# A change to a kernel

A Trainium2 kernel in raw Bass. Each change is traced through the code before it is run; then its result is given, and at the end why.

## The inputs

From the reference program:

~~~python
D_MODEL = 1024
BATCH = 1
SEQ = 256
DEPTH = 1
EPS = 1e-5
NEG_INF = -1e30
A_HEADS = 8
A_HEAD_DIM = 64
A_WIDTH = A_HEADS * A_HEAD_DIM
A_PATTERNS = ((128, 1), (512, 4), (2048, 16))
A_QBLOCK = 64
B_HEADS = 8
B_NOPE = 64
B_ROPE = 32
B_V = 64
B_WIDTH = B_HEADS * B_V
Q_LORA = 256
KV_LORA = 128
ROPE_THETA = 10000.0
B_QBLOCK = 128
OFF_QA = 0
OFF_KA = OFF_QA + A_WIDTH
OFF_VA = OFF_KA + A_WIDTH
OFF_CQ = OFF_VA + A_WIDTH
OFF_CKV = OFF_CQ + Q_LORA
OFF_KR = OFF_CKV + KV_LORA
OFF_GA = OFF_KR + B_ROPE
OFF_GB = OFF_GA + D_MODEL
IN_COLS = OFF_GB + D_MODEL
N_EXPERTS = 32
TOP_K = 4
D_EXPERT = D_MODEL
SWIGLU_LIMIT = 7.0
SWIGLU_ALPHA = 1.702
MOE_BLOCK = 256
kernel_name = "hybrid_dilated_mla_moe_encoder"
_drawn_inputs = setup_inputs
def setup_inputs(seed: int = 0) -> dict:
    key = jax.random.key(seed)
    ks = jax.random.split(key, 20)
    n = jax.random.normal
    f = jnp.float32
    return {
        "x": n(ks[0], (BATCH, SEQ, D_MODEL), f),
        "norm1_g": 1.0 + 0.02 * n(ks[1], (DEPTH, D_MODEL), f),
        "w_in": n(ks[2], (DEPTH, D_MODEL, IN_COLS), f) * D_MODEL ** -0.5,
        "q_a_norm_g": 1.0 + 0.02 * n(ks[3], (DEPTH, Q_LORA), f),
        "kv_a_norm_g": 1.0 + 0.02 * n(ks[4], (DEPTH, KV_LORA), f),
        "w_uq": n(ks[5], (DEPTH, Q_LORA, B_HEADS, B_NOPE + B_ROPE), f) * Q_LORA ** -0.5,
        "w_uk": n(ks[6], (DEPTH, KV_LORA, B_HEADS, B_NOPE), f) * KV_LORA ** -0.5,
        "w_uv": n(ks[7], (DEPTH, KV_LORA, B_HEADS, B_V), f) * KV_LORA ** -0.5,
        "w_a_out": n(ks[8], (DEPTH, A_WIDTH, D_MODEL), f) * A_WIDTH ** -0.5,
        "w_b_out": n(ks[9], (DEPTH, B_WIDTH, D_MODEL), f) * B_WIDTH ** -0.5,
        "w_o": n(ks[10], (DEPTH, D_MODEL, D_MODEL), f) * D_MODEL ** -0.5,
        "norm2_g": 1.0 + 0.02 * n(ks[11], (DEPTH, D_MODEL), f),
        "w_router": n(ks[12], (DEPTH, D_MODEL, N_EXPERTS), f) * D_MODEL ** -0.5,
        "b_router": 0.01 * n(ks[13], (DEPTH, N_EXPERTS), f),
        "w_gate_up": n(ks[14], (DEPTH, N_EXPERTS, D_MODEL, 2 * D_EXPERT), f) * D_MODEL ** -0.5,
        "b_gate_up": 0.02 * n(ks[15], (DEPTH, N_EXPERTS, 2 * D_EXPERT), f),
        "w_down": n(ks[16], (DEPTH, N_EXPERTS, D_EXPERT, D_MODEL), f) * D_EXPERT ** -0.5,
        "b_down": 0.02 * n(ks[17], (DEPTH, N_EXPERTS, D_MODEL), f),
        "final_g": 1.0 + 0.02 * n(ks[18], (D_MODEL,), f),
    }
def setup_inputs(seed=0):
    import zlib
    import numpy as np
    out = dict(_drawn_inputs(seed))
    spreads = {}
    factors = {'q_a_norm_g': 8.0,
     'kv_a_norm_g': 5.21,
     'b_gate_up': 5.153,
     'b_down': 24.136,
     'final_g': 24.584,
     'norm2_g': 3.252,
     'b_router': 4.075}
    for name, (base, spread) in spreads.items():
        noise = np.random.default_rng([zlib.crc32(name.encode()), seed]).standard_normal(out[name].shape)
        drawn = base * np.exp(spread * noise) if base else spread * noise
        out[name] = __import__('jax').numpy.asarray(drawn.astype(out[name].dtype))
    for name, factor in factors.items():
        out[name] = (out[name] * factor).astype(out[name].dtype)
    return out
~~~

## The kernel

This version passes the check below. Parts that the changes do not touch are left out, as marked.

~~~python
import math
from contextlib import ExitStack
import numpy as np
import concourse.bass as bass
from concourse import mybir
F32 = mybir.dt.float32
I32 = mybir.dt.int32
ALU = mybir.AluOpType
ACT = mybir.ActivationFunctionType
AX_X = mybir.AxisListType.X
P = 128
D = 1024
SEQ = 256
TT = SEQ // P
KT = D // P
EPS = 1e-5
HEADS = 8
HD = 64
AW = HEADS * HD
NOPE, ROPE = 64, 32
# ... lines 21 to 29 left out
BIG = 3e38
E = 32
TOP = 4
F = D
LIMIT, ALPHA = 7.0, 1.702
CAP = 64
ROUNDS = SEQ // CAP
BANK = 512
# ... lines 38 to 49 left out
def constants():
    p = np.arange(P)
    ident = np.eye(P)
# ... lines 53 to 60 left out
    before = (p[:, None] < p[None, :]).astype(np.float32)
    ones = np.ones((P, P))
    fold = np.tile(np.eye(E), (P // E, 1))
# ... lines 64 to 74 left out
def build(nc, x, norm1_g, w_in, q_a_norm_g, kv_a_norm_g, w_uq, w_uk, w_uv, w_a_out, w_b_out, w_o,
          norm2_g, w_router, b_router, w_gate_up, b_gate_up, w_down, b_down, final_g, table, out):
# ... lines 77 to 79 left out
    with ExitStack() as ctx:
        def sb(name, shape, dt=F32):
            return ctx.enter_context(nc.sbuf_tensor(name, shape, dt))
        def sem(name):
            return ctx.enter_context(nc.semaphore(name))
        ring = sb("ring", [P, RING, SLOT])
        xrow = sb("xrow", [P, TT, D])
        const = sb("const", [P, fixed_width])
# ... lines 88 to 93 stand in the diff
        sums = sb("sums", [P, 16])
        warm = sb("warm", [P, 2])
        soft = sb("soft", [P, 2, 8])
        logits = sb("logits", [P, TT, E + TOP])
        struck = sb("struck", [P, TT, E + TOP])
        best = sb("best", [P, TT, 8])
        strike = sb("strike", [P, TT, 8])
        chosen = sb("chosen", [P, TT, E])
        expo = sb("expo", [P, TT, E])
        routing = sb("routing", [P, TT, 2 * E])
        places = sb("places", [P, TT, ROUNDS * E])
        over = sb("over", [1, ROUNDS * E + 1], I32)
        areas = {"h": 2048, "a": 4096, "g": 4096 + TT * ROPE, "s": 3072, "o": 2048, "t": 2 * (SEQ + P)}
        arena = {n: sb(f"area_{n}", [P, w]) for n, w in areas.items()}
        def view(area, at, *shape):
            n = int(np.prod(shape))
            v = arena[area][:, at:at + n]
            if len(shape) == 2:
                v = v.rearrange("p (a b) -> p a b", a=shape[0])
            if len(shape) == 3:
                v = v.rearrange("p (a b c) -> p a b c", a=shape[0], b=shape[1])
            return v
        hT = view("h", 0, KT, SEQ)
        xs = view("a", 0, TT, D)
        qmT = view("a", 0, HEADS, SEQ)
        kT = view("a", 2048, HEADS // 2, SEQ)
        va = view("a", 3072, TT, AW)
        qTb = view("a", 0, HEADS, SEQ)
        kTb = view("a", 2048, HEADS, SEQ)
        qb = xrow[:, :, 0:HEADS * QK_B]
        kcat = view("g", 0, TT, HEADS, QK_B)
        cn = view("g", 1536, TT, Q_RANK + KV_RANK)
        cT = view("g", 2304, 3, SEQ)
        rope_a = view("g", 3072, TT, HEADS, ROPE)
        rope_b = view("g", 3584, TT, HEADS, ROPE)
        kr = view("g", 4096, TT, ROPE)
        gateT = view("g", 0, 2 * KT, SEQ)
        vb = view("s", 0, TT, AW)
        probs = view("s", 1024, 2, TT, SEQ)
        probsT = view("s", 2048, 2, TT, SEQ)
        oT = view("o", 0, HEADS, SEQ)
# ... lines 135 to 143 stand in the diff
        actT = view("g", 3584, BANK)
        gf = view("s", 0, D)
# ... lines 146 to 153 stand in the diff
        log_count = arena["t"][:, SEQ + P:2 * (SEQ + P)]
        def cst(name):
            a, n = place[name]
            return const[:, a:a + n]
        ident = cst("ident")
        cos2 = cst("cos").rearrange("p (t n) -> p t n", t=TT)
        sin2 = cst("sin").rearrange("p (t n) -> p t n", t=TT)
# ... lines 161 to 166 stand in the diff
        loaded = [sem(f"slot_loaded{s}") for s in range(RING)]
        freed = sem("ring_freed")
        squares, power, ms = sem("squares"), sem("power"), sem("mean_squares")
        xs_ready, hT_ps, hT_v, hT_a = sem("xs_ready"), sem("hT_ps"), sem("hT_vector"), sem("hT_scalar")
        zeroed, cleared = sem("zeroed"), sem("cleared")
        lat_sq, cn_ready, kr_ready = sem("latent_squares"), sem("cn_ready"), sem("kr_ready")
        q_ready, k_ready = sem("q_ready"), sem("k_ready")
        cT_ps, cT_ready = sem("cT_ps"), sem("cT_ready")
        va_ready = sem("va_ready")
        uq_half, qb_ready, kvb_ready = sem("uq_half"), sem("qb_ready"), sem("kvb_ready")
        roped, rope_step = sem("roped"), sem("rope_step")
        s_done, max_ready, dve_step = sem("scores_done"), sem("max_ready"), sem("dve_step")
        exp_done, probs_ready = sem("exp_done"), sem("probs_ready")
        pT_ps, pT_ready, pv_done, o_ready = sem("probsT_ps"), sem("probsT_ready"), sem("pv_done"), sem("o_ready")
        bT_ps, bq_ready, bk_ready = sem("bT_ps"), sem("bq_ready"), sem("bk_ready")
        gz_ready, gates_on = sem("gate_z_ready"), sem("gates_on")
# ... lines 183 to 195 stand in the diff
        v_up, v_cl, v_sig, v_act, v_aTd, v_aT, v_yd, v_y = (sem("over_" + n) for n in (
            "up_done", "clamped", "sig", "act", "actT_done", "actT", "y_done", "y"))
        v_cl2, v_raised = sem("over_clamped_up"), sem("over_raised")
        total, fin_sq, fin_ready, s_out = sem("total"), sem("fin_squares"), sem("fin_ready"), sem("stored")
        x_rows = x[0].rearrange("(t p) d -> p t d", p=P)
        out_rows = out[0].rearrange("(t p) d -> p t d", p=P)
# ... lines 202 to 215 left out
        def _(sp):
# ... lines 217 to 235 left out
            for t in range(TT):
                sp.dma_start(xrow[:, t:t + 1, :], x_rows[:, t:t + 1, :]).then_inc(s_x[t], 16)
# ... lines 238 to 256 left out
            with sp.If(any_over > 0):
                done = sp.alloc_register("over_done_sp")
                sp.reg_mov(done, 0)
                with sp.Fori(1, ROUNDS) as r:
                    with sp.Fori(0, E) as e:
                        need = sp.value_load(over[0:1, bass.ds(r * E + e, 1)])
                        with sp.If(need > 0):
# ... lines 264 to 266 left out
                            sp.wait_ge(scattered, k + 1)
                            for j in range(UP_SLOTS):
                                sp.dma_start(ring[:, j:j + 1, :], up_rows[:, bass.ds(row + j, 1), :]).then_inc(v_loaded, 16)
                            for j in range(DOWN_SLOTS):
                                sp.dma_start(slot(UP_SLOTS + j, 2, D), down_rows[:, bass.ds(row + 2 * j, 2), :]).then_inc(v_loaded, 16)
# ... lines 272 to 275 left out
        def _(pool):
# ... lines 277 to 279 left out
            pool.tensor_tensor(sums[:, 2:4], sums[:, 2:4], eps[:, 0:2], ALU.pow).then_inc(power, 1)
            pool.wait_ge(hT_ps, 4)
            pool.memset(qmT, 0.0).then_inc(cleared, 1)
            pool.wait_ge(ms, 2)
            pool.tensor_tensor(sums[:, 8:12], sums[:, 8:12], eps[:, 0:4], ALU.pow).then_inc(power, 1)
            steps = 0
            def turn(rows, a, b, heads):
                nonlocal steps
                half = ROPE // 2
                if heads:
                    c, s = (t.unsqueeze(2).to_broadcast([P, TT, HEADS, ROPE]) for t in (cos2, sin2))
                else:
                    c, s = cos2, sin2
                pool.tensor_tensor(a, rows, c, ALU.mult).then_inc(rope_step, 1)
                pool.tensor_tensor(b, rows, s, ALU.mult).then_inc(rope_step, 1)
                steps += 2
                pool.wait_ge(rope_step, steps)
                if heads:
                    pool.tensor_tensor(rows[:, :, :, 0:half], a[:, :, :, 0:half], b[:, :, :, half:ROPE], ALU.add)
                    return pool.tensor_tensor(rows[:, :, :, half:ROPE], a[:, :, :, half:ROPE], b[:, :, :, 0:half], ALU.add)
                pool.tensor_tensor(rows[:, :, 0:half], a[:, :, 0:half], b[:, :, half:ROPE], ALU.add)
                return pool.tensor_tensor(rows[:, :, half:ROPE], a[:, :, half:ROPE], b[:, :, 0:half], ALU.add)
            pool.wait_ge(kr_ready, 1)
            turn(kr, kr_c[:, :, :], kr_b[:, :, :], False).then_inc(rope_step, 1)
            steps += 1
            pool.wait_ge(rope_step, steps)
            pool.tensor_copy(kcat[:, :, :, NOPE:QK_B], kr.unsqueeze(2).to_broadcast([P, TT, HEADS, ROPE])).then_inc(roped, 1)
# ... lines 307 to 326 stand in the diff
            with nc.allow_non_contiguous_dma(reason="norm weights as columns, 1.4k words"):
# ... lines 328 to 333 stand in the diff
            for t in range(TT):
                act.wait_ge(s_x[t], 16)
                act.activation(arena["h"][:, t * D:(t + 1) * D], xrow[:, t, :], ACT.Square, accum_out=sums[:, t:t + 1]).then_inc(squares, 1)
            act.wait_ge(s_small, 48)
            act.wait_ge(squares, TT)
            for j in (2, 3):
                act.wait_ge(hT_ps, j + 1)
                for k in range(2):
                    last = act.activation(hT[:, 2 * j + k, :], ps[:, j, k * SEQ:(k + 1) * SEQ], ACT.Copy,
                                          scale=g1[:, 2 * j + k:2 * j + k + 1])
                last.then_inc(hT_a, 1)
            for t in range(TT):
                act.wait_ge(freed, through("latent"))
                act.activation(cn[:, t, 0:Q_RANK], ps[:, 4 + t, 0:Q_RANK], ACT.Square, accum_out=sums[:, 4 + t:5 + t])
                act.activation(cn[:, t, Q_RANK:], ps[:, 4 + t, Q_RANK:Q_RANK + KV_RANK], ACT.Square,
                               accum_out=sums[:, 6 + t:7 + t]).then_inc(lat_sq, 1)
# ... lines 350 to 354 left out
            def exps(k):
                act.wait_ge(max_ready, k + 1)
                for t in range(TT):
                    src, scale = (probs[:, k % 2, t, :], 1.0) if k < HEADS else (ps[:, k % 2, t * SEQ:(t + 1) * SEQ], SCALE_B)
                    last = act.activation(probs[:, k % 2, t, :], src, ACT.Exp, bias=soft[:, k % 2, t:t + 1], scale=scale,
                                          accum_out=soft[:, k % 2, 2 + t:3 + t])
                last.then_inc(exp_done, 1)
            def take_probsT(k):
                act.wait_ge(pT_ps, k + 1)
                act.activation(probsT[:, k % 2], ps[:, 2 + k % 2, :].rearrange("p (a b) -> p a b", a=TT), ACT.Copy).then_inc(pT_ready, 1)
# ... lines 365 to 370 left out
            for k in range(HEADS):
# ... lines 372 to 374 left out
                if k in (2, 3):
# ... lines 376 to 378 left out
                    act.activation(qb[:, t, 5 * QK_B:], ps[:, 7, 0:3 * QK_B], ACT.Copy).then_inc(qb_ready, 1)
                if k in (4, 5):
                    act.wait_ge(freed, through(("uk", "uv")[k - 4]))
                    for t in range(TT):
                        if k == 4:
                            last = act.activation(kcat[:, t, :, 0:NOPE], ps[:, 6 + t, :].rearrange("p (h e) -> p h e", h=HEADS), ACT.Copy)
                        else:
                            last = act.activation(vb[:, t, :], ps[:, 6 + t, :], ACT.Copy)
                    last.then_inc(kvb_ready, 1)
            for p in range(HEADS // 2):
                act.wait_ge(bT_ps, 2 * p + 1)
                act.activation(qTb[0:QK_B, 2 * p:2 * p + 2, :], ps[0:QK_B, 4 + (2 * p) % 4, :].rearrange("p (a b) -> p a b", a=2),
                               ACT.Copy).then_inc(bq_ready, 1)
            act.wait_ge(bT_ps, HEADS)
            act.dma_start(xrow[:, :, :], x_rows).then_inc(s_xagain, 16)
            exps(HEADS)
            exps(HEADS + 1)
            for k in range(HEADS, 2 * HEADS):
                take_probsT(k)
                if k + 2 < 2 * HEADS:
# ... lines 399 to 423 stand in the diff
            def take_mix(dst):
                return act.activation(dst, ps[:, MIX, :], ACT.Copy)
            act.wait_ge(gathered, 1)
# ... lines 427 to 432 stand in the diff
                    act.wait_ge(gathered, e + 2)
                    take_mix(x_e).then_inc(xe_ready, 1)
                    act.wait_ge(xT_done, e + 2)
                    take_mix(xT_e[:, (u + 1) % 2]).then_inc(xT_ready, 1)
                    act.wait_ge(gT_done, e + 1)
                    take_mix(gatedT[:, u % 2].rearrange("p a b -> p (a b)")).then_inc(gT_ready, 1)
# ... lines 439 to 441 left out
                    act.activation(y_e, ps[:, Y, :], ACT.Copy).then_inc(y_ready, 1)
            act.wait_ge(over_ready, 1)
            any_over = act.value_load(over[0:1, ROUNDS * E:ROUNDS * E + 1])
            with act.If(any_over > 0):
                done = act.alloc_register("over_done_act")
                act.reg_mov(done, 0)
                with act.Fori(1, ROUNDS) as r:
                    with act.Fori(0, E) as e:
                        need = act.value_load(over[0:1, bass.ds(r * E + e, 1)])
                        with act.If(need > 0):
# ... lines 452 to 457 left out
                            take_mix(gatedT[:, 0].rearrange("p a b -> p (a b)")).then_inc(v_gT, 1)
                            act.wait_ge(v_cl, k + 1)
                            act.activation(sig, gate_c, ACT.Sigmoid, scale=ALPHA).then_inc(v_sig, 1)
                            act.wait_ge(v_yd, k + 1)
                            act.activation(y_e, ps[:, Y, :], ACT.Copy).then_inc(v_y, 1)
                            act.reg_add(done, done, 1)
# ... lines 464 to 475 stand in the diff
            def step_wait():
                dve.wait_ge(dve_step, step[0])
            def stepped(ins):
                ins.then_inc(dve_step, 1)
                step[0] += 1
            dve.wait_ge(squares, TT)
            dve.tensor_scalar(sums[:, 2:4], sums[:, 0:2], 1.0 / D, EPS, ALU.mult, ALU.add).then_inc(ms, 1)
            dve.wait_ge(power, 1)
            for t in range(TT):
                dve.wait_ge(s_x[t], 16)
                dve.tensor_scalar(xs[:, t, :], xrow[:, t, :], sums[:, 2 + t:3 + t], None, ALU.mult).then_inc(xs_ready, 1)
            dve.wait_ge(s_small, 48)
            for j in (0, 1):
                dve.wait_ge(hT_ps, j + 1)
                dve.tensor_tensor(hT[:, 2 * j:2 * j + 2, :], ps[:, j, :].rearrange("p (a b) -> p a b", a=2),
                                  g1[:, 2 * j:2 * j + 2].unsqueeze(2).to_broadcast([P, 2, SEQ]), ALU.mult).then_inc(hT_v, 1)
            dve.wait_ge(lat_sq, TT)
            stepped(dve.tensor_scalar(sums[:, 8:10], sums[:, 4:6], 1.0 / Q_RANK, EPS, ALU.mult, ALU.add))
            dve.tensor_scalar(sums[:, 10:12], sums[:, 6:8], 1.0 / KV_RANK, EPS, ALU.mult, ALU.add).then_inc(ms, 1)
# ... lines 495 to 503 left out
            dve.wait_ge(cleared, 1)
# ... lines 505 to 512 left out
            dve.tensor_scalar(cT[:, 2, :], ps[:, 7, 0:SEQ], gkv[:, 0:1], None, ALU.mult).then_inc(cT_ready, 1)
            def maxes(k):
# ... lines 515 to 529 left out
                step_wait()
                dve.tensor_scalar(soft[:, b, 0:2], soft[:, b, 6:8], -1.0 if k < HEADS else -SCALE_B, None, ALU.mult).then_inc(max_ready, 1)
            def norms(k):
# ... lines 533 to 535 left out
                step_wait()
# ... lines 537 to 539 left out
            def take_o(p):
                dve.wait_ge(pv_done, p + 1)
# ... lines 542 to 559 left out
                dve.tensor_copy(kTb[0:QK_B, 2 * p:2 * p + 2, :], ps[0:QK_B, 4 + (2 * p + 1) % 4, :].rearrange("p (a b) -> p a b", a=2)).then_inc(bk_ready, 1)
            maxes(HEADS)
            maxes(HEADS + 1)
# ... lines 563 to 568 stand in the diff
                    norms(k + 2)
                if k > HEADS and k % 2 == 0:
                    take_o(k // 2 - 1)
# ... lines 572 to 574 left out
            for d in range(KT):
                dve.wait_ge(ab_done, d + 1)
                dve.wait_ge(gates_on, d % 4 + 1)
                stepped(dve.tensor_tensor(gateT[:, d:d + KT + 1:KT, :], gateT[:, d:d + KT + 1:KT, :],
                                          ps[:, d % 4, :].rearrange("p (a b) -> p a b", a=2), ALU.mult))
# ... lines 580 to 623 stand in the diff
                stepped(dve.tensor_scalar(places[:, :, r * E:(r + 1) * E], struck[:, :, 0:E], -float(1 + CAP * r), None, ALU.add))
            step_wait()
            def build_picks(b, je):
                for t in range(TT):
                    last = dve.tensor_scalar(pick[:, b, t, :], slots[:, 0:CAP], places[:, t, bass.ds(je, 1)], None, ALU.is_equal)
                return last
            def build_gated(b, e, je):
                for t in range(TT):
                    dve.tensor_scalar(gated[:, b, t, :], slots, places[:, t, bass.ds(je, 1)], routing[:, t, bass.ds(e, 1)],
                                      ALU.is_equal, ALU.mult)
                return dve.tensor_copy(expert_row[:, b, :], ident[:, bass.ds(e, 1)].to_broadcast([P, CAP]))
# ... lines 635 to 641 left out
            stepped(dve.tensor_tensor(expo[:, :, :], expo[:, :, :], chosen[:, :, :], ALU.mult))
            step_wait()
            stepped(dve.tensor_reduce(sums[:, 4:6], expo[:, :, :], AX_X, ALU.add))
            step_wait()
            stepped(dve.reciprocal(sums[:, 6:8], sums[:, 4:6]))
            step_wait()
            for t in range(TT):
# ... lines 649 to 663 stand in the diff
                    dve.wait_ge(up_done, e + 1)
                    clamp_gate().then_inc(clamped, 1)
# ... lines 666 to 668 left out
                    dve.scalar_tensor_tensor(out=up_c, in0=up_c, scalar=1.0, in1=gate_c, op0=ALU.add, op1=ALU.mult).then_inc(raised, 1)
                    dve.wait_ge(raised, e + 1)
                    dve.wait_ge(sig_ready, e + 1)
                    dve.tensor_tensor(act_v, up_c, sig, ALU.mult).then_inc(act_ready, 1)
                    dve.wait_ge(actT_done, e + 1)
# ... lines 674 to 683 stand in the diff
                    with dve.Fori(0, E) as e:
                        need = dve.value_load(over[0:1, bass.ds(r * E + e, 1)])
                        with dve.If(need > 0):
                            k = dve.snap(done)
                            build_picks(0, r * E + e)
                            build_gated(0, e, r * E + e).then_inc(v_pick, 1)
# ... lines 690 to 694 left out
                            dve.scalar_tensor_tensor(out=up_c, in0=up_c, scalar=1.0, in1=gate_c, op0=ALU.add, op1=ALU.mult).then_inc(v_raised, 1)
                            dve.wait_ge(v_raised, k + 1)
                            dve.wait_ge(v_sig, k + 1)
                            dve.tensor_tensor(act_v, up_c, sig, ALU.mult).then_inc(v_act, 1)
                            dve.wait_ge(v_aTd, k + 1)
                            dve.tensor_copy(actT, ps[:, MIX, :]).then_inc(v_aT, 1)
                            dve.wait_ge(scattered, k + 2)
                            dve.reg_add(done, done, 1)
# ... lines 703 to 716 stand in the diff
                pe.wait_ge(loaded[n % RING], 16 * (n // RING + 1))
            pe.wait_ge(s_const, 16)
            pe.wait_ge(xs_ready, TT)
            for j in range(4):
                for k in range(2):
                    for t in range(TT):
                        a = (2 * j + k) * P
                        last = pe.transpose(ps[:, j, k * SEQ + t * P:k * SEQ + (t + 1) * P], xs[:, t, a:a + P], ident)
# ... lines 725 to 727 left out
            for k in range(KT):
# ... lines 729 to 731 left out
                for t in range(TT):
                    last = pe.matmul(ps[:, 4 + t, 0:LATENT], hT[:, k, t * P:(t + 1) * P], w[:, k % 4, :], start=k == 0, stop=k == KT - 1)
# ... lines 734 to 767 left out
            def attend(p):
# ... lines 769 to 777 left out
                last.then_inc(pv_done, 1)
# ... lines 779 to 849 left out
            for d in range(KT):
# ... lines 851 to 857 left out
                for m in range(2):
                    w = slot(FIRST["out"] + d // 4 * 2 + m, 4, BANK)
# ... lines 860 to 862 left out
                    if m == 0 and d % 4 == 3:
                        last.then_inc(freed, 1)
# ... lines 865 to 870 stand in the diff
                        arrived(FIRST["wo"] + k // 2)
                    if t == 0:
                        pe.wait_ge(merged, k + 1)
                    w = slot(FIRST["wo"] + k // 2, 2, D)
                    for n in range(2):
                        last = pe.matmul(ps[:, 4 + 2 * t + n, :], gateT[:, k, t * P:(t + 1) * P], w[:, k % 2, n * BANK:(n + 1) * BANK],
                                         start=k == 0, stop=k == KT - 1)
                    if t == 0 and k == 0:
                        last.then_inc(freed, 1)
                    if t == 0 and k == KT - 1:
# ... lines 881 to 910 stand in the diff
                        last = pe.matmul(ps[n * CAP:(n + 1) * CAP, MIX, :], pick[:, b, t, :], h2[:, t, n * BANK:(n + 1) * BANK],
                                         start=t == 0, stop=t == TT - 1)
                return last
            def turn(rows):
# ... lines 915 to 924 stand in the diff
                return rows[:, a:a + CAP]
            def up_tile(b, k, w):
                for bank in (GATE, UP):
                    for n in range(2):
                        a = (bank - GATE) * F + n * BANK
                        last = pe.matmul(ps[n * CAP:(n + 1) * CAP, bank, :], lhs(xT_e[:, b], k), w[:, a:a + BANK],
                                         start=k == 0, stop=False, skip_group_check=True)
                return last
            def up_biases(b):
                for bank in (GATE, UP):
                    for n in range(2):
                        a = (bank - GATE) * F + n * BANK
                        last = pe.matmul(ps[n * CAP:(n + 1) * CAP, bank, :], expert_row[:, b, :], up_bias[:, a:a + BANK],
                                         start=False, stop=True, skip_group_check=True)
                return last
            def down_tile(k, w):
                for n in range(2):
# ... lines 942 to 968 stand in the diff
                    e = i * UNROLL + u
                    b = u % 2
# ... lines 971 to 974 left out
                    for k in range(KT):
# ... lines 976 to 983 left out
                        if k == 5:
                            pe.wait_ge(xT_ready, e + 2)
                            pe.wait_ge(gated_ready, e + 1)
                            turn_gated(b).then_inc(gT_done, 1)
                    up_biases(b).then_inc(up_done, 1)
                    pe.wait_ge(y_ready, e + 1)
                    scatter(1 - b)
# ... lines 991 to 994 left out
                    for j in range(DOWN_SLOTS):
                        n = use(UP_SLOTS + j)
                        w = slot(n, 2, D)
                        down_tile(2 * j, w[:, 0, :])
# ... lines 999 to 1005 stand in the diff
                done = pe.alloc_register("over_done_pe")
                pe.reg_mov(done, 0)
                with pe.Fori(1, ROUNDS) as r:
                    with pe.Fori(0, E) as e:
                        need = pe.value_load(over[0:1, bass.ds(r * E + e, 1)])
                        with pe.If(need > 0):
# ... lines 1012 to 1017 left out
                            turn_gated(0).then_inc(v_gTd, 1)
                            pe.wait_ge(v_loaded, k * (16 * PER_EXPERT) + 16 * PER_EXPERT)
                            for j in range(KT):
# ... lines 1021 to 1030 left out
                            scatter(0).then_inc(scattered, 1)
# ... lines 1032 to 1052 left out
~~~

## The check

Each version is built for the chip and then run in the instruction-level simulator with its race detector on. The run must end, and the outputs must be finite and agree with the reference within bounds. A version can fail by a data race, a semaphore race, a deadlock, NaN or inf, wrong values, a read of memory that it has not written, or a refusal by the build. The simulator fills memory that was never written with NaN and refuses most reads of bytes that still belong to an earlier tile.

## Change 1, to the kernel above

~~~diff
--- before.py
+++ after.py
@@ -88,6 +88,7 @@
         g1 = sb("g1", [P, KT])
         gq = sb("gq", [P, Q_RANK // P])
         gkv = sb("gkv", [P, 1])
+        g2_col = sb("g2_col", [P, KT])
         router_w = sb("router_w", [P, KT, E])
         router_b = sb("router_b", [P, E])
         eps = sb("eps", [P, 8])
@@ -135,9 +136,8 @@
         kr_b, kr_c = sb("kr_b", [P, TT, ROPE]), sb("kr_c", [P, TT, ROPE])
         h2 = view("h", 0, TT, D)
         up_bias = view("a", 0, 2 * F)
-        down_bias = view("a", 2048, D)
-        g2 = view("a", 3072, D)
-        h2T = view("g", 0, KT, SEQ)
+        g2 = view("a", 2048, D)
+        x2T = view("g", 2048, KT, SEQ)
         gate_c, up_c, sig, act_v = (view("g", 512 * n, BANK) for n in range(4))
         x_e = view("g", 2048, BANK)
         xT_e = view("g", 2560, 2, BANK)
@@ -146,8 +146,7 @@
         y_e = view("s", 1024, BANK)
         pick = view("s", 1536, 2, TT, CAP)
         expert_row = view("s", 1792, 2, CAP)
-        routT = view("s", 1920, SEQ)
-        part_rows = view("s", 2176, SEQ)
+        part_rows = view("s", 1920, TT, P)
         gated = view("o", 0, 2, TT, 4 * CAP)
         gatedT = view("o", 1024, 2, 4, P)
         dist = arena["t"][:, 0:SEQ + P]
@@ -161,6 +160,7 @@
         slots, before, ones, fold = (cst(n) for n in ("slots", "before", "ones", "fold"))
         ps = ctx.enter_context(nc.psum_tensor("ps", [P, 8, BANK], F32))
         GATE, UP, Y, MIX = 4, 5, 6, 7
+        s_g2c = sem("g2_col_loaded")
         s_x, s_const, s_tab, s_small, s_mid = (sem("x_loaded0"), sem("x_loaded1")), sem("const_loaded"), sem("table_loaded"), sem("small_loaded"), sem("mid_loaded")
         s_xagain = sem("x_again")
         s_bias = sem("bias_loaded")
@@ -183,13 +183,16 @@
         ab_done, merged = sem("ab_done"), sem("merged")
         wo_half = sem("wo_half")
         x2_ready, x2_sq, h2_ready = sem("x2_ready"), sem("x2_squares"), sem("h2_ready")
-        h2T_ps, h2T_v, h2T_a = sem("h2T_ps"), sem("h2T_vector"), sem("h2T_scalar")
+        x2T_ps, x2T_v, x2T_a = sem("x2T_ps"), sem("x2T_vector"), sem("x2T_scalar")
+        router_ready = sem("router_ready")
         part_done, part_ready, logit_done, top_ready, expo_ready = sem("part_done"), sem("part_ready"), sem("logit_done"), sem("top_ready"), sem("expo_ready")
-        chosen_ready, rout_ready, count_done, routT_ps, routT_ready = sem("chosen_ready"), sem("rout_ready"), sem("count_done"), sem("routT_ps"), sem("routT_ready")
+        chosen_ready, rout_ready, count_done = sem("chosen_ready"), sem("rout_ready"), sem("count_done")
+        first_gates, first_ps, down_bias_in = sem("first_gates"), sem("first_ps"), sem("down_bias_loaded")
         over_ready, moe_zero = sem("over_ready"), sem("moe_zero")
         pick_ready, gated_ready, gathered, xe_ready, xT_done, xT_ready = (sem(n) for n in ("pick_ready", "gated_ready", "gathered", "xe_ready", "xT_done", "xT_ready"))
         gT_done, gT_ready, up_done, clamped, sig_ready = (sem(n) for n in ("gatedT_done", "gatedT_ready", "up_done", "clamped", "sig_ready"))
         act_ready, actT_done, actT_ready, y_ready = (sem(n) for n in ("act_ready", "actT_done", "actT_ready", "y_ready"))
+        first_rows = sem("first_rows")
         clamped2, raised, scattered = sem("clamped_up"), sem("raised"), sem("scattered")
         v_loaded, v_pick, v_gathered, v_xe, v_xTd, v_xT, v_gTd, v_gT = (sem("over_" + n) for n in (
             "loaded", "pick", "gathered", "xe", "xT_done", "xT", "gatedT_done", "gatedT"))
@@ -307,20 +310,18 @@
             pool.wait_ge(qb_ready, 2)
             turn(qb.rearrange("p t (h e) -> p t h e", h=HEADS)[:, :, :, NOPE:QK_B], rope_a, rope_b, True).then_inc(roped, 1)
             pool.wait_ge(s_done, 2 * HEADS)
-            pool.memset(arena["a"][:, 0:2048 + D], 0.0).then_inc(cleared, 1)
+            pool.memset(up_bias, 0.0).then_inc(cleared, 1)
             pool.wait_ge(pv_done, HEADS)
-            pool.memset(routT, 0.0).then_inc(moe_zero, 1)
+            pool.memset(y_e, 0.0).then_inc(cleared, 1)
             pool.memset(routing[:, :, :], 0.0).then_inc(moe_zero, 1)
             pool.memset(logits[:, :, E:E + TOP], BIG).then_inc(moe_zero, 1)
             pool.memset(strike[:, :, TOP:8], BIG).then_inc(moe_zero, 1)
-            pool.wait_ge(ab_done, KT)
-            pool.memset(gatedT[:, 1], 0.0).then_inc(moe_zero, 1)
             for n in range(2 * TT):
                 t = n % TT
                 pool.wait_ge(ms, 3 + n)
                 pool.tensor_tensor(sums[:, 2 + t:3 + t], sums[:, 2 + t:3 + t], eps[:, 0:1], ALU.pow).then_inc(power, 1)
                 if n == TT - 1:
-                    pool.memset(y_e, 0.0).then_inc(y_ready, 1)
+                    pool.memset(gated[:, 1], 0.0).then_inc(moe_zero, 1)
         @block.scalar
         def _(act):
             nc.scalar.dma_start(const[:, :], table[:, 0:fixed_width]).then_inc(s_const, 16)
@@ -328,6 +329,7 @@
                 act.dma_start(g1[:, :], norm1_g[0].rearrange("(k p) -> p k", p=P)).then_inc(s_small, 16)
                 act.dma_start(gq[:, :], q_a_norm_g[0].rearrange("(k p) -> p k", p=P)).then_inc(s_small, 16)
                 act.dma_start(gkv[:, :], kv_a_norm_g[0].rearrange("(k p) -> p k", p=P)).then_inc(s_small, 16)
+                act.dma_start(g2_col[:, :], norm2_g[0].rearrange("(k p) -> p k", p=P)).then_inc(s_g2c, 16)
             act.dma_start(arena["t"][:, :], table[:, fixed_width:table_width]).then_inc(s_tab, 16)
             act.dma_start(router_w[:, :, :], w_router[0].rearrange("(k p) e -> p k e", p=P)).then_inc(s_mid, 16)
             act.dma_start(router_b[:, :], b_router[0:1, :].to_broadcast([P, E])).then_inc(s_mid, 16)
@@ -399,25 +401,26 @@
                     exps(k + 2)
             act.wait_ge(cleared, 2)
             act.dma_start(up_bias[0:E, :], b_gate_up[0]).then_inc(s_bias, 16)
-            act.dma_start(down_bias[0:E, :], b_down[0]).then_inc(s_bias, 16)
             act.dma_start(g2[:, :], norm2_g[0:1, :].to_broadcast([P, D])).then_inc(s_bias, 16)
-            act.wait_ge(pv_done, HEADS)
+            act.wait_ge(cleared, 3)
+            for n in range(2):
+                act.dma_start(y_e[n * CAP:n * CAP + E, :], b_down[0][:, n * BANK:(n + 1) * BANK]).then_inc(down_bias_in, 16)
             act.dma_start(gf[:, :], final_g.rearrange("(a d) -> a d", a=1).to_broadcast([P, D])).then_inc(s_bias, 16)
             for n in range(4):
                 act.wait_ge(gz_ready, 8)
                 act.activation(gateT[:, n:2 * KT:4, :], gateT[:, n:2 * KT:4, :], ACT.Sigmoid).then_inc(gates_on, 1)
             for t in range(TT):
+                act.wait_ge(x2T_ps, 2 * t + 2)
+                act.activation(x2T[:, 4:8, t * P:(t + 1) * P], ps[:, 2 * t + 1, :].rearrange("p (a b) -> p a b", a=4), ACT.Copy).then_inc(x2T_a, 1)
                 for n in range(2):
                     act.wait_ge(x2_ready, 2 * t + n + 1)
-                    a = 2 * D + (2 * t + n) * BANK
-                    act.activation(arena["g"][:, a:a + BANK], xrow[:, t, n * BANK:(n + 1) * BANK], ACT.Square,
+                    a = (2 * t + n) * BANK
+                    act.activation(arena["o"][:, a:a + BANK], xrow[:, t, n * BANK:(n + 1) * BANK], ACT.Square,
                                    accum_out=sums[:, 4 + 2 * t + n:5 + 2 * t + n]).then_inc(x2_sq, 1)
-                act.wait_ge(h2T_ps, 2 * t + 2)
-                act.activation(h2T[:, 4:8, t * P:(t + 1) * P], ps[:, 2 * t + 1, :].rearrange("p (a b) -> p a b", a=4), ACT.Copy).then_inc(h2T_a, 1)
             act.wait_ge(zeroed, 1)
             act.activation(warm[:, 0:1], eps[:, 0:1], ACT.Exp)
-            act.wait_ge(top_ready, 1)
-            for t in range(TT):
+            for t in range(TT):
+                act.wait_ge(top_ready, t + 1)
                 last = act.activation(expo[:, t, :], logits[:, t, 0:E], ACT.Exp, bias=sums[:, 12 + t:13 + t])
             last.then_inc(expo_ready, 1)
             act.activation(warm[:, 1:2], eps[:, 0:1], ACT.Sigmoid)
@@ -427,6 +430,8 @@
             take_mix(x_e).then_inc(xe_ready, 1)
             act.wait_ge(xT_done, 1)
             take_mix(xT_e[:, 0]).then_inc(xT_ready, 1)
+            act.wait_ge(first_ps, 1)
+            act.activation(gatedT[:, 1].rearrange("p a b -> p (a b)"), ps[:, Y, :], ACT.Copy).then_inc(y_ready, 1)
             with act.Fori(0, E // UNROLL) as i:
                 for u in range(UNROLL):
                     e = i * UNROLL + u
@@ -464,12 +469,15 @@
                         act.nop()
                 act.nop()
             for t in range(TT):
-                act.wait_ge(total, t + 1)
-                act.activation(h2[:, t, :], xrow[:, t, :], ACT.Square, accum_out=sums[:, t:t + 1]).then_inc(fin_sq, 1)
-            for t in range(TT):
-                act.wait_ge(fin_ready, t + 1)
-                act.dma_start(out_rows[:, t:t + 1, :], xrow[:, t:t + 1, :]).then_inc(s_out, 16)
-            act.wait_ge(s_out, 16 * TT)
+                for n in range(2):
+                    act.wait_ge(total, 2 * t + n + 1)
+                    act.activation(h2[:, t, n * BANK:(n + 1) * BANK], xrow[:, t, n * BANK:(n + 1) * BANK], ACT.Square,
+                                   accum_out=sums[:, 4 + 2 * t + n:5 + 2 * t + n]).then_inc(fin_sq, 1)
+            for m in range(2 * TT):
+                t, a = m // 2, m % 2 * BANK
+                act.wait_ge(fin_ready, m + 1)
+                act.dma_start(out_rows[:, t:t + 1, a:a + BANK], xrow[:, t:t + 1, a:a + BANK]).then_inc(s_out, 16)
+            act.wait_ge(s_out, 16 * 2 * TT)
         @block.vector
         def _(dve):
             step = [0]
@@ -563,6 +571,9 @@
             norms(HEADS)
             norms(HEADS + 1)
             take_gates(0)
+            dve.wait_ge(s_mid, 32)
+            dve.wait_ge(s_g2c, 16)
+            dve.tensor_tensor(router_w[:, :, :], router_w[:, :, :], g2_col[:, :].unsqueeze(2).to_broadcast([P, KT, E]), ALU.mult).then_inc(router_ready, 1)
             for k in range(HEADS, 2 * HEADS):
                 if k + 2 < 2 * HEADS:
                     maxes(k + 2)
@@ -580,44 +591,39 @@
                 step_wait()
                 dve.tensor_tensor(gateT[:, d, :], gateT[:, d, :], gateT[:, KT + d, :], ALU.add).then_inc(merged, 1)
             dve.wait_ge(s_xagain, 16)
-            dve.wait_ge(s_bias, 64)
+            dve.wait_ge(s_bias, 48)
+            dve.wait_ge(moe_zero, 3)
             for t in range(TT):
                 dve.wait_ge(*((wo_half, 1), (freed, through("wo")))[t])
                 for n in range(2):
                     dve.tensor_tensor(xrow[:, t, n * BANK:(n + 1) * BANK], xrow[:, t, n * BANK:(n + 1) * BANK], ps[:, 4 + 2 * t + n, :],
                                       ALU.add).then_inc(x2_ready, 1)
+                dve.wait_ge(x2T_ps, 2 * t + 1)
+                dve.tensor_copy(x2T[:, 0:4, t * P:(t + 1) * P], ps[:, 2 * t, :].rearrange("p (a b) -> p a b", a=4)).then_inc(x2T_v, 1)
                 dve.wait_ge(x2_sq, 2 * t + 2)
                 stepped(dve.tensor_tensor(sums[:, t:t + 1], sums[:, 4 + 2 * t:5 + 2 * t], sums[:, 5 + 2 * t:6 + 2 * t], ALU.add))
                 step_wait()
                 dve.tensor_scalar(sums[:, 2 + t:3 + t], sums[:, t:t + 1], 1.0 / D, EPS, ALU.mult, ALU.add).then_inc(ms, 1)
+                dve.wait_ge(part_done, t + 1)
+                dve.tensor_copy(part_rows[:, t, :], ps[:, 4, 0:P]).then_inc(part_ready, 1)
                 dve.wait_ge(power, 3 + t)
+                dve.wait_ge(logit_done, t + 1)
+                stepped(dve.scalar_tensor_tensor(out=logits[:, t, 0:E], in0=ps[:, 5, t * E:(t + 1) * E], scalar=sums[:, 2 + t:3 + t],
+                                                 in1=router_b[:, :], op0=ALU.mult, op1=ALU.add))
+                step_wait()
+                stepped(dve.max(best[:, t, :], logits[:, t, 0:E]))
+                step_wait()
+                dve.tensor_scalar(sums[:, 12 + t:13 + t], best[:, t, 0:1], -1.0, None, ALU.mult).then_inc(top_ready, 1)
+                stepped(dve.tensor_copy(strike[:, t, 0:TOP], best[:, t, 0:TOP]))
+                step_wait()
+                stepped(dve.match_replace(struck[:, t, :], strike[:, t, :], logits[:, t, :], -BIG))
+                step_wait()
+                dve.tensor_scalar(chosen[:, t, :], struck[:, t, 0:E], -BIG, None, ALU.is_equal).then_inc(chosen_ready, 1)
                 dve.scalar_tensor_tensor(out=h2[:, t, :], in0=xrow[:, t, :], scalar=sums[:, 2 + t:3 + t], in1=g2,
                                          op0=ALU.mult, op1=ALU.mult).then_inc(h2_ready, 1)
-                dve.wait_ge(h2T_ps, 2 * t + 1)
-                dve.tensor_copy(h2T[:, 0:4, t * P:(t + 1) * P], ps[:, 2 * t, :].rearrange("p (a b) -> p a b", a=4)).then_inc(h2T_v, 1)
-            dve.wait_ge(part_done, 1)
-            dve.tensor_copy(part_rows, ps[:, 4, 0:SEQ]).then_inc(part_ready, 1)
-            dve.wait_ge(s_mid, 32)
-            dve.wait_ge(logit_done, 1)
-            dve.wait_ge(moe_zero, 5)
-            stepped(dve.tensor_tensor(logits[:, :, 0:E], ps[:, 1, 0:TT * E].rearrange("p (t e) -> p t e", t=TT),
-                                      router_b[:, :].unsqueeze(1).to_broadcast([P, TT, E]), ALU.add))
-            step_wait()
-            for t in range(TT):
-                last = dve.max(best[:, t, :], logits[:, t, 0:E])
-            stepped(last)
-            step_wait()
-            dve.tensor_scalar(sums[:, 12:14], best[:, :, 0:1].rearrange("p t a -> p (t a)"), -1.0, None, ALU.mult).then_inc(top_ready, 1)
-            stepped(dve.tensor_copy(strike[:, :, 0:TOP], best[:, :, 0:TOP]))
-            step_wait()
-            for t in range(TT):
-                last = dve.match_replace(struck[:, t, :], strike[:, t, :], logits[:, t, :], -BIG)
-            stepped(last)
-            step_wait()
-            dve.tensor_scalar(chosen[:, :, :], struck[:, :, 0:E], -BIG, None, ALU.is_equal).then_inc(chosen_ready, 1)
-            dve.wait_ge(chosen_ready, 1)
+            dve.wait_ge(chosen_ready, TT)
             dve.wait_ge(count_done, 1)
-            stepped(dve.scalar_tensor_tensor(out=struck[:, :, 0:E], in0=ps[:, 2, 0:TT * E].rearrange("p (t e) -> p t e", t=TT),
+            stepped(dve.scalar_tensor_tensor(out=struck[:, :, 0:E], in0=ps[:, 0, 0:TT * E].rearrange("p (t e) -> p t e", t=TT),
                                              scalar=1.0, in1=chosen[:, :, :], op0=ALU.add, op1=ALU.mult))
             step_wait()
             for r in range(ROUNDS):
@@ -649,15 +655,19 @@
                 last = dve.tensor_scalar(routing[:, t, 0:E], expo[:, t, :], sums[:, 6 + t:7 + t], None, ALU.mult)
             last.then_inc(rout_ready, 1)
             dve.wait_ge(rout_ready, 1)
-            for b in range(2):
-                build_gated(b, b, b).then_inc(gated_ready, 1)
+            build_gated(0, 0, 0).then_inc(gated_ready, 1)
+            dve.wait_ge(moe_zero, 4)
+            for n in range(2):
+                a = n * 3 * CAP
+                last = dve.tensor_copy(gated[:, 1, :, a:a + E], routing[:, :, 0:E])
+            last.then_inc(first_gates, 1)
             for r in range(ROUNDS):
-                stepped(dve.tensor_scalar(over[0:1, r * E:(r + 1) * E], ps[0:1, 2, TT * E:(TT + 1) * E], float(CAP * r), None, ALU.is_gt))
-            stepped(dve.tensor_reduce(sums[0:1, 14:15], ps[0:1, 2, TT * E:(TT + 1) * E], AX_X, ALU.max))
+                stepped(dve.tensor_scalar(over[0:1, r * E:(r + 1) * E], ps[0:1, 0, TT * E:(TT + 1) * E], float(CAP * r), None, ALU.is_gt))
+            stepped(dve.tensor_reduce(sums[0:1, 14:15], ps[0:1, 0, TT * E:(TT + 1) * E], AX_X, ALU.max))
             step_wait()
             dve.tensor_scalar(over[0:1, ROUNDS * E:ROUNDS * E + 1], sums[0:1, 14:15], float(CAP), None, ALU.is_gt).then_inc(over_ready, 1)
-            dve.wait_ge(routT_ps, 1)
-            dve.tensor_copy(routT[0:E, :], ps[0:E, 3, 0:SEQ]).then_inc(routT_ready, 1)
+            dve.wait_ge(first_ps, 1)
+            build_gated(1, 1, 1).then_inc(gated_ready, 1)
             with dve.Fori(0, E // UNROLL) as i:
                 for u in range(UNROLL):
                     e = i * UNROLL + u
@@ -674,10 +684,10 @@
                     dve.tensor_copy(actT, ps[:, MIX, :]).then_inc(actT_ready, 1)
                     build_picks(u % 2, e + 2).then_inc(pick_ready, 1)
                     build_gated(u % 2, e + 2, e + 2).then_inc(gated_ready, 1)
-            dve.wait_ge(scattered, 1)
             dve.wait_ge(over_ready, 1)
             any_over = dve.value_load(over[0:1, ROUNDS * E:ROUNDS * E + 1])
             with dve.If(any_over > 0):
+                dve.wait_ge(scattered, 1)
                 done = dve.alloc_register("over_done_dve")
                 dve.reg_mov(done, 0)
                 with dve.Fori(1, ROUNDS) as r:
@@ -703,14 +713,20 @@
                         dve.nop()
                 dve.nop()
             for t in range(TT):
-                dve.tensor_tensor(xrow[:, t, :], xrow[:, t, :], ps[:, 2 * t:2 * t + 2, :].rearrange("p a b -> p (a b)"), ALU.add).then_inc(total, 1)
-            for t in range(TT):
-                dve.wait_ge(fin_sq, t + 1)
+                dve.wait_ge((first_rows, scattered)[t], 1)
+                for n in range(2):
+                    dve.tensor_tensor(xrow[:, t, n * BANK:(n + 1) * BANK], xrow[:, t, n * BANK:(n + 1) * BANK], ps[:, 2 * t + n, :],
+                                      ALU.add).then_inc(total, 1)
+            for t in range(TT):
+                dve.wait_ge(fin_sq, 2 * t + 2)
+                stepped(dve.tensor_tensor(sums[:, t:t + 1], sums[:, 4 + 2 * t:5 + 2 * t], sums[:, 5 + 2 * t:6 + 2 * t], ALU.add))
+                step_wait()
                 dve.tensor_scalar(sums[:, 2 + t:3 + t], sums[:, t:t + 1], 1.0 / D, EPS, ALU.mult, ALU.add).then_inc(ms, 1)
-            for t in range(TT):
                 dve.wait_ge(power, 5 + t)
-                dve.scalar_tensor_tensor(out=xrow[:, t, :], in0=xrow[:, t, :], scalar=sums[:, 2 + t:3 + t], in1=gf,
-                                         op0=ALU.mult, op1=ALU.mult).then_inc(fin_ready, 1)
+                for n in range(2):
+                    half = xrow[:, t, n * BANK:(n + 1) * BANK]
+                    dve.scalar_tensor_tensor(out=half, in0=half, scalar=sums[:, 2 + t:3 + t], in1=gf[:, n * BANK:(n + 1) * BANK],
+                                             op0=ALU.mult, op1=ALU.mult).then_inc(fin_ready, 1)
         @block.tensor
         def _(pe):
             def arrived(n):
@@ -865,6 +881,24 @@
                     if m == 0 and d == 4:
                         last.then_inc(freed, 1)
                 last.then_inc(ab_done, 1)
+            def turn_rows(t):
+                for j in range(2):
+                    pe.wait_ge(x2_ready, 2 * t + j + 1)
+                    for k in range(4):
+                        a = (4 * j + k) * P
+                        last = pe.transpose(ps[:, 2 * t + j, k * P:(k + 1) * P], xrow[:, t, a:a + P], ident)
+                    last.then_inc(x2T_ps, 1)
+            def route(t):
+                pe.wait_ge(router_ready, 1)
+                pe.wait_ge(x2T_v, t + 1)
+                pe.wait_ge(x2T_a, t + 1)
+                for k in range(KT):
+                    q = k % 4
+                    last = pe.matmul(ps[q * E:(q + 1) * E, 4, 0:P], router_w[:, k, :], x2T[:, k, t * P:(t + 1) * P], start=k < 4, stop=k >= 4)
+                last.then_inc(part_done, 1)
+            def add_parts(t):
+                pe.wait_ge(part_ready, t + 1)
+                pe.matmul(ps[:, 5, t * E:(t + 1) * E], part_rows[:, t, :], fold, start=True, stop=True).then_inc(logit_done, 1)
             for t in range(TT):
                 for k in range(KT):
                     if t == 0 and k % 2 == 0:
@@ -881,30 +915,22 @@
                         last.then_inc(wo_half, 1)
                     if t == 1 and k % 2:
                         last.then_inc(freed, 1)
-            for t in range(TT):
-                pe.wait_ge(h2_ready, t + 1)
-                for j in range(2):
-                    for k in range(4):
-                        a = (4 * j + k) * P
-                        last = pe.transpose(ps[:, 2 * t + j, k * P:(k + 1) * P], h2[:, t, a:a + P], ident)
-                    last.then_inc(h2T_ps, 1)
-            pe.wait_ge(s_mid, 32)
-            pe.wait_ge(h2T_v, 2)
-            pe.wait_ge(h2T_a, 2)
-            for k in range(KT):
-                q = k % 4
-                last = pe.matmul(ps[q * E:(q + 1) * E, 4, 0:SEQ], router_w[:, k, :], h2T[:, k, :], start=k < 4, stop=k >= 4)
-            last.then_inc(part_done, 1)
-            pe.wait_ge(part_ready, 1)
-            for t in range(TT):
-                last = pe.matmul(ps[:, 1, t * E:(t + 1) * E], part_rows[:, t * P:(t + 1) * P], fold, start=True, stop=True)
-            last.then_inc(logit_done, 1)
+                    if t == 1 and k == 3:
+                        turn_rows(0)
+                    if t == 1 and k == 5:
+                        route(0)
+                    if t == 1 and k == 6:
+                        add_parts(0)
+            turn_rows(1)
+            route(1)
+            add_parts(1)
             pe.wait_ge(chosen_ready, 1)
-            pe.matmul(ps[:, 2, 0:E], before, chosen[:, 0, :], start=True, stop=True)
-            pe.matmul(ps[:, 2, E:2 * E], ones, chosen[:, 0, :], start=True, stop=False)
-            pe.matmul(ps[:, 2, E:2 * E], before, chosen[:, 1, :], start=False, stop=True)
-            pe.matmul(ps[:, 2, 2 * E:3 * E], ones, chosen[:, 0, :], start=True, stop=False)
-            pe.matmul(ps[:, 2, 2 * E:3 * E], ones, chosen[:, 1, :], start=False, stop=True).then_inc(count_done, 1)
+            pe.matmul(ps[:, 0, 0:E], before, chosen[:, 0, :], start=True, stop=True)
+            pe.matmul(ps[:, 0, 2 * E:3 * E], ones, chosen[:, 0, :], start=True, stop=False, skip_group_check=True)
+            pe.matmul(ps[:, 0, E:2 * E], ones, chosen[:, 0, :], start=False, stop=False, skip_group_check=True)
+            pe.wait_ge(chosen_ready, 2)
+            pe.matmul(ps[:, 0, E:2 * E], before, chosen[:, 1, :], start=False, stop=True, skip_group_check=True)
+            pe.matmul(ps[:, 0, 2 * E:3 * E], ones, chosen[:, 1, :], start=False, stop=True, skip_group_check=True).then_inc(count_done, 1)
             def gather(b):
                 for t in range(TT):
                     for n in range(2):
@@ -915,10 +941,10 @@
                 for c in range(4):
                     last = pe.transpose(ps[:, MIX, c * P:(c + 1) * P], rows[:, c * P:(c + 1) * P], ident)
                 return last
-            def turn_gated(b):
+            def turn_gated(b, bank=MIX):
                 for n in range(2):
                     for t in range(TT):
-                        last = pe.transpose(ps[:, MIX, (2 * n + t) * P:(2 * n + t + 1) * P], gated[:, b, t, n * P:(n + 1) * P], ident)
+                        last = pe.transpose(ps[:, bank, (2 * n + t) * P:(2 * n + t + 1) * P], gated[:, b, t, n * P:(n + 1) * P], ident)
                 return last
             def lhs(rows, k):
                 a = k % 4 * P + k // 4 * CAP
@@ -942,27 +968,22 @@
                     last = pe.matmul(ps[n * CAP:(n + 1) * CAP, Y, :], lhs(actT, k), w[:, n * BANK:(n + 1) * BANK],
                                      start=k == 0, stop=k == KT - 1, skip_group_check=True)
                 return last
-            def scatter(b):
-                for t in range(TT):
+            def scatter(b, tiles=range(TT)):
+                for t in tiles:
                     for n in range(2):
                         last = pe.matmul(ps[:, 2 * t + n, :], gatedT[:, b, 2 * n + t, :], y_e, start=False, stop=False, skip_group_check=True)
                 return last
             pe.wait_ge(pick_ready, 1)
+            pe.wait_ge(h2_ready, TT)
             gather(0).then_inc(gathered, 1)
             pe.wait_ge(xe_ready, 1)
             turn(x_e).then_inc(xT_done, 1)
-            pe.wait_ge(rout_ready, 1)
-            for t in range(TT):
-                last = pe.transpose(ps[0:E, 3, t * P:(t + 1) * P], routing[:, t, 0:E], ident)
-            last.then_inc(routT_ps, 1)
-            pe.wait_ge(routT_ready, 1)
+            pe.wait_ge(first_gates, 1)
+            turn_gated(1, Y).then_inc(first_ps, 1)
             pe.wait_ge(over_ready, 1)
-            pe.wait_ge(s_bias, 64)
-            for t in range(TT):
-                for n in range(2):
-                    pe.matmul(ps[:, 2 * t + n, :], routT[:, t * P:(t + 1) * P], down_bias[:, n * BANK:(n + 1) * BANK],
-                              start=True, stop=False, skip_group_check=True)
-            pe.wait_ge(moe_zero, 5)
+            for n in range(4):
+                pe.matmul(ps[:, n, 0:2], ident, routing[:, 0, E:E + 2], start=True, stop=False, skip_group_check=True)
+            pe.wait_ge(down_bias_in, 32)
             pe.wait_ge(xT_ready, 1)
             with pe.Fori(0, E // UNROLL) as i:
                 for u in range(UNROLL):
@@ -999,7 +1020,8 @@
                         last = down_tile(2 * j + 1, w[:, 1, :])
                         last.then_inc(freed, 1)
             pe.wait_ge(y_ready, E + 1)
-            scatter((E - 1) % 2).then_inc(scattered, 1)
+            for t in range(TT):
+                scatter((E - 1) % 2, (t,)).then_inc((first_rows, scattered)[t], 1)
             pe.wait_ge(over_ready, 1)
             any_over = pe.value_load(over[0:1, ROUNDS * E:ROUNDS * E + 1])
             with pe.If(any_over > 0):
~~~

### Trace

1. Inventory, in diff order.
- New `g2_col` [128, 8], 32 bytes per partition.
- `g2` moves to a[2048:3072]; `x2T` is g[2048:4096]; `part_rows` is s[1920:2176]; `down_bias` and `routT` go.
- Semaphores: six new (`s_g2c`, `router_ready`, `first_gates`, `first_ps`, `down_bias_in`, `first_rows`), two gone, some renamed.
- Pool: `y_e` zeroed after `pv_done`; `gated[:, 1]` zeroed at n=1; `moe_zero` now totals 4, `cleared` 3.
- Scalar: `b_down` loaded into `y_e`; squares spill into area o; `expo` per t; `gatedT[:, 1]` copied from bank Y; output stored in halves.
- Vector: `router_w` scaled by `g2_col`; routing per t; final norm in halves.
- Tensor: `turn_rows`, `route` and `add_parts` interleaved with wo; counts in bank 0; zero seeding of banks 0-3; last scatter split.

2. Area a. `pool.memset(up_bias, 0.0)` covers a[0:2048] after `s_done` 16. Is a[2048:3072] free of `kTb` when `g2` arrives? Its DMA follows `act.wait_ge(cleared, 2)`, hence the last score. Rows 32-127 of `up_bias` stay zero. All 128 rows of `g2` are loaded by the broadcast.

3. Area s. `y_e` is s[1024:1536], formerly `probs`. The memset follows `pv_done` 8, and `act.wait_ge(cleared, 3)` precedes its DMAs and the `gf` load over `vb`. The deleted scalar `pv_done` wait is thus implied. `s_bias` now has three DMAs, 48, which vector awaits. Tensor lost its `s_bias` wait, but reads `up_bias` only after `x2_ready`, which vector issues after that wait.

4. Area g. `gateT` is g[0:4096]; its upper half is consumed by the `merged` adds. `x2T` lands in that upper half while wo t=1 still reads g[0:2048]. Transposes wait on `x2_ready`, after all merges on vector; both `x2T` copies wait on `x2T_ps`. No shared bytes are live. `x_e`, `xT_e` and `actT` reuse `x2T` after route(1), through `gathered`.

5. Area o. Squares write o[0:2048] in blocks of 512, over `oT`, after `x2_ready` and so after the ab matmuls. Pool zeros o[512:1024] after `ms` 4, which vector issues after `x2_sq` 4, so every square is done. Vector's `build_gated(0,0,0)` writes o[0:512], also after `x2_sq` 4.

6. Router arithmetic. `g2_col` uses "(k p) -> p k", the same order as `router_w`. Logits become rstd * (x2 · g2w) + b, equal to the former expression up to rounding. `s_mid` 32 and `s_g2c` 16 precede the in-place multiply; `router_ready` precedes tensor's reads. `router_b` is covered by the same wait.

7. Can the interleaving deadlock? At t=1, k=3 tensor awaits `x2_ready` 1 and 2; vector needs `wo_half`, given at t=0, k=7, plus `moe_zero` 3, which pool gives before its power loop. Scalar gets `x2T_ps` 2, copies, then squares; vector gets `x2T_ps` 1, copies, gets `x2_sq` 2 and issues `ms` 3. At k=5 route(0) gets `x2T_v` 1 and `x2T_a` 1. At k=6 add_parts(0) needs `part_ready` 1, following `part_done` 1. Vector then gets `power` 3 and `logit_done` 1. For t=1 it awaits wo's last frees, which tensor reaches without more from vector. No cycle.

8. PSUM banks. turn_rows(0) fills banks 0 and 1, whose ab results vector read before `x2_ready`. route(0) takes bank 4 and add_parts(0) bank 5, both emptied by `x2_ready` 2; wo continues in 6 and 7. turn_rows(1) fills 2 and 3. Does route(1) meet a read of bank 4, or add_parts(1) one of bank 5? Vector's t=0 reads precede `x2_ready` 3, so no.

9. Counts, bank 0. The first matmul writes 0:32; the second, with start, clears the bank's bits and writes 64:96; the third, without start, finds 32:64 clear and overwrites; the fourth and fifth add. The Trainium skill's page on PSUM states that start clears bits and keeps data, so 0:32 survives. `chosen_ready` 2 precedes the tile-1 terms, and `count_done` the reads.

10. Seeding. After `over_ready`, `ident` times `routing[:, 0, E:E + 2]` (zeros) writes columns 0:2 of banks 0-3 with start. By the same rule the first scatter adds to zero there and overwrites columns 2-511. Could routing be unset? `moe_zero` 3 includes its memset, and vector awaited it. Scatter covers all 128 partitions, so nothing stale remains.

11. Down bias. `gated[:, 1]` has gates at columns 0:32 and 192:224. turn_gated(1, Y) puts the first at rows 0:32 of blocks 0 and 1, the second at 192-128 = 64, rows 64:96 of blocks 2 and 3. `y_e` holds `b_down` halves in rows 0:32 and 64:96, zeros elsewhere. At e=0, scatter(1-b) is scatter(1), adding exactly the weighted bias. `y_ready` 1 now comes from the `gatedT` copy and `down_bias_in` 32 covers `y_e`. The copy also releases bank Y before the first `down_tile`, which follows the `y_ready` wait.

12. Rebuilding `gated[:, 1]`: `dve.wait_ge(first_ps, 1)` precedes build_gated(1,1,1), and `gated_ready` reaches 2 before e=1 asks for it. Vector issues `over_ready` before waiting for `first_ps`; tensor issues `first_ps` before waiting for `over_ready`. The order is live. gather(0) gained `h2_ready` 2, replacing the deleted transpose waits.

13. Tail. Vector reads banks 0 and 1 after `first_rows` while tensor may write 2 and 3: different banks. With overflow, vector awaits `scattered` 1 first, then `scattered` k+2 per expert, so late scatters are finished. `total` counts 4; `fin_sq` 2 and 4; `ms` 5 and 6; `power` 5 and 6; `fin_ready` 4; `s_out` 64. Scalar rewrites h2 and sums[4:8] only after `total`, long after gathers and routing. Each stored half was completed under its own `fin_ready` value.

14. Per-tile selection. logits, best, strike and struck chain through `step_wait`. The BIG pads come from `moe_zero` 3. `top_ready` t+1 guards each exponential's bias and logits. Operands are legal: each vector instruction has at most one PSUM tensor, and pool touches only SBUF.

15. Weighing: nothing found fails. The riskiest new access is the bias route through `gatedT[:, 1]` and `y_e`, closed by `first_ps`, `y_ready` 1 and `down_bias_in` 32. The left-out loop lines keep a small doubt. The forecast is a pass.

Verdict before the run: it passes the check (chance of passing: 85 in 100).

### Result

The version passed the check.

## Why change 1 passed

A near version failed with a data race:

~~~text
RaceCondition: Single-core race (core 0)
WRITE(area_o) without proper synchronization with prior op READ(area_o) which is PE instruction #569, but this WRITE is only synchronized with PE instructions through #565.
Prior Instruction I-2386 :  PE Matmult out=[dt.float32@ps_set+1536:[[4096, 128], [1, 2]]] in=[dt.float32@const_set:[[800, 128], [1, 2]], dt.float32@area_o_set+576:[[2048, 128], [1, 128]]] start_tensor_calc=True stop_tensor_calc=False tile_size=(128, 128) tile_position=(0, 0) 
[cut]
~~~

From that version to this one:

~~~diff
--- before.py
+++ after.py
@@ -983,5 +983,5 @@
             pe.wait_ge(over_ready, 1)
             for n in range(4):
-                pe.matmul(ps[:, n, 0:2], gated[:, 1, 0, CAP:CAP + P], ident[:, 0:2], start=True, stop=False, skip_group_check=True)
+                pe.matmul(ps[:, n, 0:2], ident, routing[:, 0, E:E + 2], start=True, stop=False, skip_group_check=True)
             pe.wait_ge(down_bias_in, 32)
             pe.wait_ge(xT_ready, 1)
~~~

The change could most easily have broken at the four matmuls that seed banks 0 to 3. They follow `turn_gated(1, Y).then_inc(first_ps, 1)` on the tensor queue, while vector waits only for `first_ps` 1 before `build_gated(1, 1, 1)` rewrites `gated[:, 1]`. Whatever the seeds read must not lie there.

The line that holds is `pe.matmul(ps[:, n, 0:2], ident, routing[:, 0, E:E + 2], ...)`. Pool zeroes `routing` under `moe_zero`, vector waits for 3 before issuing `over_ready`, and tensor waits for `over_ready`. The printed writer after the memset fills only `routing[:, t, 0:E]`, so columns 32 and 33 stay zero.

The near version read `gated[:, 1, 0, CAP:CAP + P]`. Its offset in area o is 512 + 64 = 576, as the message prints, and output 1536 = 3 × 512 is bank 3, the fourth seed. PE #569 is thus the fourth seed; synchronization through #565 leaves four instructions, consistent with stopping at `first_ps`. The printed part of the message does not name the writing instruction; it is likely `build_gated(1, 1, 1)`.

The rule comes from the message: a write must be synchronized with every earlier read of its bytes by another engine. An increment placed before a read covers nothing of it.

On a chip. No chip run of this version is shown, and a pass in the simulator leaves that open.

The trace in hindsight. The forecast was right. Step 10 came nearest: it showed that `routing` is zeroed before the seeds read it, by `moe_zero` 3 and `over_ready`. It did not ask whether a later write could reach those columns. Step 12 noted that `first_ps` precedes `build_gated(1, 1, 1)`, but not that the seeds come after that increment and so need an operand outside `gated[:, 1]`. Step 15 named the bias route as riskiest; the near version failed at the seeds instead. The pass settles, for the simulator and only for the paths that this run took, the small doubt that step 15 kept about the left-out loop lines.

To carry over. When a matmul borrows zeros from a buffer that another engine later refills, check that the semaphore releasing the refill is raised at or after that matmul by an engine instruction or a drain (a trailing nop alone is no completion signal), or that the zeros lie in columns nothing rewrites.
